# A change to a kernel

A Trainium2 kernel in raw Bass. Each change is traced through the code before it is run; then its result is given, and at the end why.

## The inputs

From the reference program:

~~~python
D_MODEL = 1024
BATCH = 1
SEQ = 256
DEPTH = 2
N_MIXERS = 2
N_META = 16
GDN_HEADS = 8
GDN_HEAD_DIM = 128
GDN_WIDTH = GDN_HEADS * GDN_HEAD_DIM
GDN_CONV = 4
CHUNK = 64
META_PAD = (-N_META) % CHUNK
SC_WIDTH = D_MODEL
SC_CONV = 3
D_FF = 2816
FFN_CONV = 3
N_LAYERS_A = (DEPTH + 1) // 2
N_LAYERS_B = DEPTH // 2
ALPHA = (2.0 * DEPTH) ** 0.25
BETA_INIT = (8.0 * DEPTH) ** -0.25
LN_EPS = 1e-5
RMS_EPS = 1e-6
L2_EPS = 1e-6
Q_BLOCK = 128
P_DIM = 256
MLA_HEADS = 8
MLA_NOPE = 64
MLA_ROPE = 32
MLA_V = 64
Q_LORA = 256
KV_LORA = 256
ROPE_BASE = 10000.0
SB_HEADS = 8
SB_DIM = 64
FOX_HEADS = 16
FOX_DIM = 64
D_FF_2 = ((-(-8 * D_MODEL // 3)) + 255) // 256 * 256
DEEPNORM_ALPHA = (2.0 * DEPTH) ** 0.25
DEEPNORM_BETA = (8.0 * DEPTH) ** -0.25
N_EVEN = (DEPTH + 1) // 2
N_ODD = DEPTH // 2
IN_A = Q_LORA + KV_LORA + MLA_ROPE
IN_B = 3 * SB_HEADS * SB_DIM
IN_C = 3 * FOX_HEADS * FOX_DIM + FOX_HEADS
MIX_A = MLA_HEADS * MLA_V + SB_HEADS * SB_DIM
def setup_inputs(seed=0):
    out = dict(first_inputs(seed))
    for name, value in second_inputs(seed + 1).items():
        if name != "x":
            out[name + "_2"] = value
    return out
def setup_inputs(seed=0):
    import zlib
    import numpy as np
    out = dict(_drawn_inputs(seed))
    spreads = {}
    factors = {'a_norm': 8.0, 'a_q_norm_2': 8.0, 'a_kv_norm_2': 8.0, 'ple_b_gate_2': 8.0}
    for name, (base, spread) in spreads.items():
        noise = np.random.default_rng([zlib.crc32(name.encode()), seed]).standard_normal(out[name].shape)
        drawn = base * np.exp(spread * noise) if base else spread * noise
        out[name] = __import__('jax').numpy.asarray(drawn.astype(out[name].dtype))
    for name, factor in factors.items():
        out[name] = (out[name] * factor).astype(out[name].dtype)
    return out
~~~

## The kernel

This version passes the check below. Parts that the changes do not touch are left out, as marked.

~~~python
from contextlib import ExitStack
import numpy as np
import concourse.bass as bass
from concourse import mybir
F32 = mybir.dt.float32
F32R = mybir.dt.float32r
ALU = mybir.AluOpType
ACT = mybir.ActivationFunctionType
AX = mybir.AxisListType.X
P = 128
D = 1024
KT = D // P
SEQ, META = 256, 16
L = SEQ + META
FF = 2816
FT = FF // P
HEADS_A = 8
CH = 128
PROB = 17
SUB = 16
ALPHA = 4.0 ** 0.25
RING = 4
# ... lines 23 to 28 left out
U = {}
NU = 0
for _n, _c in _SIZES:
    U[_n] = NU
# ... lines 33 to 69 left out
LAST_ORDER = [_last_order(n) for n in range(8)]
# ... lines 71 to 78 left out
def _bank_uses():
    names = ["gates", "decay1", "decay2", "decay3", "decay4", "mean", "ss_k", "rk"]
# ... lines 81 to 92 stand in the diff
SUB_BANKS = [(0, 1, 14), (2, 3, 10), (4, 5, 6), (7, 8, 9, 11, 12, 13)]
SUB_PLACE = {_j: (_b, PROB * sum(SUB - 1 - _i for _i in _js[:_n])) for _b, _js in enumerate(SUB_BANKS) for _n, _j in enumerate(_js)}
GROUPS = [slice(0, 6), slice(6, 12), slice(12, PROB)]
CHUNK = [slice(0, META), slice(META, META + CH), slice(META + CH, L)]
Q_PART = [slice(0, META + CH), slice(META + CH, L)]
PART = [slice(0, N_MIX - CH), slice(N_MIX - CH, N_MIX)]
def conv_unit(j):
    return U["kq"] + j if j < 12 else U["qv"] + j - 12
# ... lines 101 to 104 left out
def build(nc, w, h0, par, ca, cb, cs, pin, out):
    with ExitStack() as ctx:
        sems = {}
        def S(name):
            if name not in sems:
                sems[name] = ctx.enter_context(nc.semaphore(name))
            return sems[name]
        def sb(name, shape, dt=F32, where=ctx):
            return where.enter_context(nc.sbuf_tensor(name, shape, dt))
# ... lines 114 to 119 left out
        x_hi = sb("x_hi", [P, KT, L], F32R)
        x_lo = sb("x_lo", [P, KT, L], F32R)
# ... lines 122 to 148 left out
        with ExitStack() as gdn:
            con_g = sb("con_g", [P, NCA - 2 * P], where=gdn)
            kqv = sb("kqv", [P, 24, L], where=gdn)
# ... lines 152 to 158 left out
            packed = sb("packed", [P, 2, P], where=gdn)
# ... lines 160 to 170 left out
            col = sb("col", [P, 9, PROB], where=gdn)
            e_last = sb("e_last", [P, 8], where=gdn)
            masks = sb("masks", [P, 3, P], F32R, where=gdn)
# ... lines 174 to 180 stand in the diff
        av = sb("av", [P, 2, N_MIX])
# ... lines 182 to 217 left out
        with ExitStack() as fox:
# ... lines 219 to 221 left out
            dn = sb("dn", [P, SEQ], F32R, where=fox)
            yp_hi = sb("yp_hi", [P, KT, SEQ], F32R, where=fox)
            yp_lo = sb("yp_lo", [P, KT, SEQ], F32R, where=fox)
            v_f = sq[:, :, :].rearrange("p a n -> p (a n)")[:, 0:2048].rearrange("p (i g n) -> p i g n", i=2, g=2)
# ... lines 226 to 235 left out
        def v_banks(g):
            first = U["f_v"] + 2 * g
            return [acc[first % RING], acc[(first + 1) % RING]]
# ... lines 239 to 250 left out
        def was_read(eng, name):
            b, n = BANK_USE[name]
            eng.wait_ge(S(f"misc{b}_free"), n + 1)
# ... lines 254 to 257 left out
        def one_head(base, hd, sign=0):
# ... lines 259 to 263 left out
        def _(sp):
            sp.dma_start(raw[:, 0, :], w[0]).then_inc(S("raw0"), 16)
            for half in range(2):
                sp.dma_start(h[:, 4 * half:4 * half + 4, :], h0[:, 4 * half:4 * half + 4, :]).then_inc(S(f"h0_in{half}"), 16)
# ... lines 268 to 297 left out
        def _(pe):
# ... lines 299 to 302 left out
            def three(o, wh, wl, xh, xl, first, last):
                pe.matmul(o, wh, xh, start=first, stop=False)
                pe.matmul(o, wh, xl, start=False, stop=False)
                return pe.matmul(o, wl, xh, start=False, stop=last)
            def panels(u0, n, N, x_set=None, x=(x_hi, x_lo)):
                def body(u, s, j, x_before=None):
                    slot = s % RING
                    start_unit(u, s)
                    for k in range(KT):
                        if x_before is not None:
# ... lines 313 to 316 left out
                    mm.then_inc(S("unit_done"), 1)
# ... lines 318 to 324 stand in the diff
                    for q, u in enumerate((u0, u0 + 1)):
                        if i == 0:
                            pe.wait_ge(S("lo_ready"), u + 1)
                            pe.wait_ge(S("acc_used"), released + q if released < u0 else u0)
                            pe.wait_ge(S("x_hi"), hi + 1)
                        elif q == 0:
                            pe.wait_ge(S("x_hi"), hi + i + 1)
                        o = acc[u % RING][:, 0:N]
                        mm = pe.matmul(o, w_hi[:, u % RING, c], x[0][:, k, 0:N], start=(i == 0), stop=False)
                        if i == q == 0 and owed[0]:
# ... lines 335 to 340 stand in the diff
                    for u in (u0, u0 + 1):
                        mm = pe.matmul(acc[u % RING][:, 0:N], w_hi[:, u % RING, c], x[1][:, k, 0:N], start=False, stop=(i == KT - 1))
                        if i == KT - 1:
                            mm.then_inc(S("unit_done"), 1)
            def pair_by_tile(u0, N, x_set, x):
                for k in range(KT):
                    pe.wait_ge(S("x_ready"), X_LO_BEFORE[x_set] + k + 1)
                    c = slice(k * P, k * P + P)
                    for u in (u0, u0 + 1):
# ... lines 350 to 352 left out
                        if k == KT - 1:
                            mm.then_inc(S("unit_done"), 1)
# ... lines 355 to 358 left out
            def variance(n, N):
                pe.wait_ge(S("sq_sum"), n + 1)
                pe.matmul(misc[0][:, 0:N], C("ones"), hs[:, 0:N], start=True, stop=True).then_inc(S("ln_var"), 1)
# ... lines 362 to 367 left out
            def row_stage(n, N, operand):
# ... lines 369 to 379 left out
                def one(u, s, k):
# ... lines 381 to 383 left out
                    mm.then_inc(S("unit_done"), 1)
# ... lines 385 to 389 left out
                for k in range(3):
                    for m in DOWN_ORDER[4:]:
                        mm = three(*parts(u0 + k, u0 + k, k, m), k == 0, False)
                    mm.then_inc(S("unit_done"), 1)
# ... lines 394 to 402 left out
                for j, m in enumerate(LAST_ORDER[n]):
                    mm = three(*parts(u0 + nk - 2, u0 + nk - 2, nk - 2, m), False, False)
                    if j == KT - 1:
                        mm.then_inc(S("unit_done"), 1)
# ... lines 407 to 492 left out
            def decayed_q(b):
                o = take(f"qg{b}")
                for i in range(2):
                    mm = pe.matmul(o[:, 256 * i:256 * i + 256], one_head(64, 2 * b - 2 + i), two_parts(1, 64)[:, META:L], start=True, stop=True)
                mm.then_inc(filled(f"qg{b}"), 1)
# ... lines 498 to 566 left out
            for c in range(2):
                pe.transpose(o[:, 8 * c:8 * c + 8], gt[0:8, 2, CHUNK[c + 1]], C("ident", slice(0, 8), 8))
# ... lines 569 to 575 left out
            pe.wait_ge(S("own_set"), 1)
            pe.wait_ge(S("sub_in"), 16)
# ... lines 578 to 586 stand in the diff
                    first_product(lv, g)
                panels(qv + 4 * lv - 16, 4, L)
                for g in range(3):
                    second_products(lv, g)
                if lv == 4:
                    pe.wait_ge(S("kqv_silu"), 12)
                    grams(1, 0, 8, "kq1")
                    grams(2, 0, 8, "kq2")
                elif lv == 5:
                    pe.wait_ge(S("kqv_silu"), 16)
# ... lines 597 to 599 left out
            turned("kt0", [packed[:, 0, :]])
            turned("kt1", [kqv[:, hd, CHUNK[1]] for hd in heads_of(0)])
            pe.wait_ge(S("packed"), 2)
            turned("vt0", [packed[:, 1, :]])
            decayed_q(1)
            was_read(pe, "vt0")
            was_read(pe, "ty6.0")
            o = take("vn0")
            pe.matmul(o[:, 0:P], Y[:, 0, :], v_beta[:, 0, :], start=True, stop=True).then_inc(filled("vn0"), 1)
            decayed_q(2)
            turned("kt2", [kqv[:, hd, CHUNK[1]] for hd in heads_of(1)])
            for c in range(2):
                turned(f"vt{c + 1}", [kqv[:, 16 + hd, CHUNK[c + 1]] for hd in heads_of(0)])
            pe.wait_ge(S("v_spread"), 1)
            was_read(pe, "kt0")
            for i in range(2):
                o = take(f"s1.{i}")
# ... lines 617 to 632 stand in the diff
                was_read(pe, f"vn1.{i}")
                o = take(f"s2.{i}")
                for hd in heads_of(i):
                    mm = pe.matmul(o[:, quarter(hd)], k_dec[:, 1 + hd, :], v_new[:, hd, :], start=True, stop=True)
                mm.then_inc(filled(f"s2.{i}"), 1)
# ... lines 638 to 640 left out
            was_read(pe, "o0")
            for i in range(2):
                was_read(pe, f"o1.{i}")
# ... lines 644 to 670 left out
            def tokens(u0, tiles, xh, xl, banks):
                n = tiles // 2
                for j in range(n):
# ... lines 674 to 686 left out
                    mm.then_inc(S("unit_done"), 1)
            def four(u, xh, xl, banks):
                slot = u % RING
                pe.wait_ge(S("lo_ready"), u + 1)
                for m in range(4):
                    for k in range(2):
                        c = slice(k * 512 + m * P, k * 512 + m * P + P)
                        mm = pe.matmul(banks[m][:, 0:SEQ], w_hi[:, slot, c], xh[:, k, 0:SEQ], start=(k == 0), stop=False)
                        if owed[0]:
                            mm.then_inc(S("unit_done"), 1)
# ... lines 697 to 699 left out
                mm.then_inc(S("unit_done"), 1)
# ... lines 701 to 738 left out
            def softmax_heads(n, base, scores, v):
                def score(hd):
                    if base + hd >= 2:
                        pe.wait_ge(S("sm_max"), base + hd - 1)
                    scores(hd).then_inc(S("sm_scores"), 1)
                def turn(hd):
                    g = base + hd
# ... lines 746 to 752 left out
                def times_v(hd):
                    g = base + hd
# ... lines 755 to 762 stand in the diff
                    pe.matmul(ob[rows, 0:256], v(0, hd), pT[:, 0:256], start=True, stop=False)
# ... lines 764 to 772 left out
            def mla_scores(hd):
                pe.wait_ge(S("sm_max"), hd) if hd else pe.wait_ge(S("acc_used"), U["m_out"])
# ... lines 775 to 836 left out
            def ffn_and_ple(i, n, up, dn, proj, gate):
# ... lines 838 to 840 left out
                pe.wait_ge(S("acc_used"), dn + 2)
# ... lines 842 to 849 stand in the diff
            pair_by_tile(U["f_f"], SEQ, "ple", (yp_hi, yp_lo))
# ... lines 851 to 853 left out
            pe.wait_ge(S("acc_used"), U["f_v"] - 2)
            tokens(U["f_v"], KT, yp_hi, yp_lo, v_banks(0))
            pe.wait_ge(S("dn_ready"), 1)
            pe.wait_ge(S("sel_set"), 1)
            pe.wait_ge(S("acc_used"), U["f_v"])
            for hd in range(2):
                scores_fox(hd).then_inc(S("sm_scores"), 1)
            tokens(U["f_v"] + 4, KT, yp_hi, yp_lo, v_banks(1))
# ... lines 862 to 867 left out
        def _(act):
# ... lines 869 to 873 left out
            def row_mean(u, s):
                if s in ROW_BASE:
                    slot = loaded(u, s)
                    if ROW_BASE[s]:
                        act.wait_ge(S("w_mean"), u + (ROW_BASE[s] - s))
                    A(unused[:, :], raw[:, slot, :], ACT.Identity, scale=-1.0 / D, accum_out=negmean[:, slot:slot + 1]).then_inc(S("w_mean"), 1)
            def split(u, s):
                if s >= NU:
                    return
                slot = loaded(u, s)
                if s >= RING:
                    act.wait_ge(S("unit_done"), u - (RING - 1))
                if s in ROW_BASE:
                    act.wait_ge(S("w_mean"), u + (ROW_BASE[s] - s + 1))
                    A(w_hi[:, slot, :], raw[:, slot, :], ACT.Identity, bias=negmean[:, slot:slot + 1]).then_inc(S("hi_ready"), 1)
                else:
                    A(w_hi[:, slot, :], raw[:, slot, :], ACT.Copy).then_inc(S("hi_ready"), 1)
            def ahead(u, s):
                split(u + RING, s + RING)
                row_mean(u + (RING + 1), s + RING + 1)
            def layer_norm(n, N):
                u0, nk = U[ROWS[n]], ROW_UNITS[n]
                full = (nk - 8) // RING
                for j in range(2):
                    act.wait_ge(S("unit_done"), u0 + j + 1)
                    if j == 0:
                        g0 = PC[f"ln_b{n}"]
                        A(x_hi[:, :, N:N + 1], prm[:, g0:g0 + 8].unsqueeze(2), ACT.Copy).then_inc(S("b_hi"), 1)
# ... lines 902 to 906 left out
                if full:
                    with act.Fori(0, full) as i:
                        for b in range(RING):
                            act.wait_ge(S("unit_done"), i * RING + (u0 + 3 + b))
                            ahead(i * RING + (u0 + 2 + b), u0 + 2 + b)
                for j in range(2 + RING * full, nk - 2):
                    act.wait_ge(S("unit_done"), u0 + j + 1)
                    ahead(u0 + j, u0 + j)
                for j, m in enumerate(LAST_ORDER[n]):
                    act.wait_ge(S("acc_used"), u0 + j + 1 if j < KT - 1 else u0 + nk)
                    k = M_ORDER.index(m) if n == 4 else m
                    if nk == KT and k >= KT - 2:
                        act.wait_ge(S("unit_done"), u0 + k + 1)
                    A(x_hi[:, m, 0:N], r[:, m, 0:N], ACT.Copy, scale=par_col(f"ln_g{n}", m)).then_inc(S("x_hi"), 1)
                    A(sq[:, m, 0:N], r[:, m, 0:N], ACT.Square).then_inc(S("ln_sq"), 1)
                x_hi_n[0] += KT
                for j in range(nk - 2, nk):
                    act.wait_ge(S("unit_done"), u0 + j + 1)
# ... lines 925 to 939 left out
            for k in range(4):
                act.wait_ge(S(f"h0_in{k // 2}"), 16)
                A(x_hi[:, 2 * k:2 * k + 2, :], h[:, 2 * k:2 * k + 2, :], ACT.Copy).then_inc(S("x_hi"), 1)
# ... lines 943 to 951 left out
            act.wait_ge(S("unit_done"), 1)
# ... lines 953 to 964 left out
            def first_tap(j):
                u = conv_unit(j)
                act.wait_ge(S("unit_done"), u + 1)
                if j >= 2:
                    act.wait_ge(S("kqv_silu"), j - 1)
                A(conv_a[:, j % 2, :], acc[u % RING][:, 0:L], ACT.Copy, scale=one_of(j * 4 + 3, "a_conv")).then_inc(S("tap0"), 1)
                if j < 23:
# ... lines 972 to 981 stand in the diff
            def conv_units(j0, n):
# ... lines 983 to 986 left out
            act.dma_start(T[:, 0:SUB - 1, :], cs).then_inc(S("sub_in"), 16)
# ... lines 988 to 1016 left out
            def z_unit(u, i):
                act.wait_ge(S("unit_done"), u + 1)
# ... lines 1019 to 1023 left out
            for n in range(5):
                o = bank_of(act, f"xb{n}")
                m = min(4, PROB - 4 * n)
                A(X[:, 4 * n:4 * n + m, :], o[:, 0:P * m].rearrange("p (a n) -> p a n", a=m), ACT.Copy).then_inc(freed(f"xb{n}"), 1)
            conv_units(12, 12)
            def scaled(name, dst, kind, which):
                o = bank_of(act, name)
                for i, (j, p) in enumerate(which):
                    a = A(dst[:, j, :], o[:, P * i:P * i + P], ACT.Copy, scale=col[:, kind, p:p + 1])
# ... lines 1033 to 1038 stand in the diff
            scaled("vt0", v_beta, K_NORM, [(0, 0)])
            o = bank_of(act, "vn0")
            A(v_new0, o[:, 0:P], ACT.Copy).then_inc(freed("vn0"), 1)
            keys(1)
            o = bank_of(act, "s1.0")
            A(state1[:, 0:4, :], o[:, :].rearrange("p (a n) -> p a n", a=4), ACT.Copy).then_inc(freed("s1.0"), 1)
            o = bank_of(act, "o0")
# ... lines 1046 to 1051 stand in the diff
            def new_values(c):
                for i in range(2):
# ... lines 1054 to 1058 left out
            bank_of(act, "ss_q0")
            was_read(act, "o0")
            A(sq[:, :, 0:META - OFF_MIX], kqv[:, 0:8, OFF_MIX:META], ACT.Square)
            for i in range(2):
                o = bank_of(act, f"o1.{i}")[:, :].rearrange("p (a n) -> p a n", a=4)
                A(sq[:, 4 * i:4 * i + 4, META - OFF_MIX:PART[0].stop], o, ACT.Square)
                A(kqv[:, 4 * i:4 * i + 4, CHUNK[1]], o, ACT.Copy).then_inc(freed(f"o1.{i}"), 1)
# ... lines 1066 to 1072 left out
            A(x_hi[:, :, PART[0]], r[:, :, PART[0]], ACT.Copy).then_inc(S("x_hi_early"), 1)
            for i in range(2):
                act.wait_ge(S("o_gated"), i + 2)
                A(x_hi[:, 4 * i:4 * i + 4, PART[1]], r[:, 4 * i:4 * i + 4, PART[1]], ACT.Copy).then_inc(S("x_hi"), 4)
# ... lines 1077 to 1081 left out
            def up_phase(u0, N, conv):
                base = ups[0] * FT
                cbase = sum(up_conv[:ups[0]]) * FT
                def pair(u, s, j, last=False):
# ... lines 1086 to 1088 left out
                    act.wait_ge(S("unit_done"), u + 1)
                    split(u + RING, s + RING)
                    act.wait_ge(S("ffn_tu"), jb + 1)
                    if conv is not None:
                        M = N - 2
                        A(cv[:, par, 0:M], tu[:, par, 0:M], ACT.Copy, scale=par_col(conv, j * 3)).then_inc(S("ffn_tap0"), 1)
                        row_mean(u + (RING + 1), s + RING + 1)
                        if last:
                            act.wait_ge(S("unit_done"), u + 2)
# ... lines 1098 to 1103 left out
                    if not last:
                        act.wait_ge(S("unit_done"), u + 2)
# ... lines 1106 to 1128 left out
            def b_tile(u, s, j):
# ... lines 1130 to 1134 left out
                act.wait_ge(S("unit_done"), u + 2)
# ... lines 1136 to 1162 left out
            def x3_high(k):
# ... lines 1164 to 1169 left out
                a.then_inc(S("x_hi"), 1)
            for j in range(5):
                u = U["m_in"] + j
                act.wait_ge(S("unit_done"), u + 1)
# ... lines 1174 to 1190 left out
            for j in range(8):
                u = U["m_sbqk"] + j
                act.wait_ge(S("unit_done"), u + 1)
# ... lines 1194 to 1211 left out
            for j in range(4):
                u = U["m_sbv"] + j
                act.wait_ge(S("unit_done"), u + 1)
# ... lines 1215 to 1218 left out
            act.wait_ge(S("unit_done"), U["m_ukn"] + 1)
            split(U["m_out"], U["m_out"])
            for j in range(2):
                u = U["m_uq"] + j
                act.wait_ge(S("unit_done"), u + 1)
# ... lines 1224 to 1234 left out
            def softmax_heads(n, base, ob):
                for hd in range(n):
                    g = base + hd
                    if hd >= 2:
# ... lines 1239 to 1244 stand in the diff
                act.wait_ge(S("sm_turned"), g + 1)
# ... lines 1246 to 1252 left out
            def o_high(m, ob, pvs):
                act.wait_ge(S("pv_done"), pvs)
                A(x_hi[:, ob + m, 0:SEQ], acc[m % 4][:, 0:SEQ], ACT.Copy).then_inc(S("x_hi"), 1)
# ... lines 1256 to 1267 left out
            def mla_high(m):
                act.wait_ge(S("pv_done"), 2 * m + 2)
                A(x_hi[:, m, 0:SEQ], acc[2 + m % 2][:, 0:SEQ], ACT.Copy).then_inc(S("x_hi"), 1)
# ... lines 1271 to 1285 left out
            def sb_high(m):
                act.wait_ge(S("sb_pv"), 2 * m + 2)
                A(x_hi[:, 4 + m, 0:SEQ], acc[m % 2][:, 0:SEQ], ACT.Copy).then_inc(S("x_hi"), 1)
            sb_soft(0)
            act.wait_ge(S("unit_done"), U["m_ukv"] + 1)
# ... lines 1291 to 1312 left out
            def y_copy(k):
                act.wait_ge(S("ple_h"), k + 1)
                A(yp_hi[:, k, 0:SEQ], h[:, k, 0:SEQ], ACT.Copy).then_inc(S("x_hi"), 1)
            def ffn_and_ple(i, n, up, dn, proj, gate):
# ... lines 1317 to 1320 left out
                for j in range(2):
                    u = proj + j
                    act.wait_ge(S("unit_done"), u + 1)
# ... lines 1324 to 1333 left out
                for m in range(KT):
                    u = gate + m
                    act.wait_ge(S("unit_done"), u + 1)
# ... lines 1337 to 1354 left out
            act.wait_ge(S("unit_done"), u + 1)
            A(fl[0:16, 0, :], acc[u % RING][0:16, 0:SEQ], ACT.Identity, bias=prm[0:16, PC["b_f"]:PC["b_f"] + 1]).then_inc(S("acc_used"), 1)
            ahead(u, u)
            for j in range(16):
                u = U["f_qk"] + j
                act.wait_ge(S("unit_done"), u + 1)
# ... lines 1361 to 1374 left out
                elif j == 2:
                    act.wait_ge(S("f_act"), 1)
                    A(fl[0:16, 1, :], fl[0:16, 1, :], ACT.Exp, scale=-1.0).then_inc(S("f_act"), 1)
                elif j == 3:
                    act.wait_ge(S("f_act"), 2)
                    A(fl[0:16, 1, :], fl[0:16, 1, :], ACT.Ln, bias=1.0).then_inc(S("f_act"), 1)
                elif j == 9:
                    act.wait_ge(S("dcum"), 1)
                    act.wait_ge(S("fox_zero"), 1)
# ... lines 1384 to 1399 stand in the diff
            ffn_and_ple(1, 7, U["up3"], U["down3"], U["proj1"], U["gate1"])
        @block.vector
        def _(dve):
# ... lines 1403 to 1409 left out
            def split(u, s):
                if s >= NU:
                    return
                slot = s % RING
                dve.wait_ge(S("hi_ready"), u + 1)
                if s in ROW_BASE:
                    V.scalar_tensor_tensor(out=w_lo[:, slot, :], in0=raw[:, slot, :], scalar=negmean[:, slot:slot + 1], in1=w_hi[:, slot, :].bitcast(F32), op0=ALU.add, op1=ALU.subtract).then_inc(S("lo_ready"), 1)
                else:
                    V.tensor_tensor(w_lo[:, slot, :], raw[:, slot, :], w_hi[:, slot, :].bitcast(F32), ALU.subtract).then_inc(S("lo_ready"), 1)
            def ahead(u, s):
                split(u + RING - 1, s + RING - 1)
            def layer_norm(n, N, off):
# ... lines 1422 to 1440 left out
                def low(j):
                    m = LAST_ORDER[n][j]
                    dve.wait_ge(S("x_hi"), x_hi_n[0] + j + 1)
                    V.scalar_tensor_tensor(out=x_lo[:, m, 0:N], in0=r[:, m, 0:N], scalar=par_col(f"ln_g{n}", m), in1=x_hi[:, m, 0:N].bitcast(F32), op0=ALU.mult, op1=ALU.subtract).then_inc(S("x_ready"), 1)
# ... lines 1445 to 1460 left out
            def times_rstd(o, u, s, N):
                dve.wait_ge(S("unit_done"), u + 1)
# ... lines 1463 to 1470 left out
            for k in (0, 2):
                dve.wait_ge(S("x_hi"), k // 2 + 1)
                V.tensor_tensor(x_lo[:, k:k + 2, :], h[:, k:k + 2, :], x_hi[:, k:k + 2, :].bitcast(F32), ALU.subtract).then_inc(S("x_ready"), 4)
# ... lines 1474 to 1487 left out
            def conv(j):
                taps(j)
                ahead(conv_unit(j), conv_unit(j))
            def taps(j):
                u = conv_unit(j)
                a, c = acc[u % RING], conv_a[:, j % 2, :]
                dve.wait_ge(S("tap0"), j + 1)
                for n in range(1, 4):
                    if n > 1:
                        dve.wait_ge(S("taps"), j * 2 + (n - 1))
                    v = V.scalar_tensor_tensor(out=c[:, n:L], in0=a[:, 0:L - n], scalar=one_of(j * 4 + (3 - n), "a_conv"), in1=c[:, n:L], op0=ALU.mult, op1=ALU.add)
                    v.then_inc(S("taps" if n < 3 else "taps_done"), 1)
# ... lines 1500 to 1505 stand in the diff
            link(V.tensor_tensor(gt[low, 2, :], gt[low, 2, :], gt[low, 1, :], ALU.add))
            link(V.tensor_scalar(gt[low, 2, :], gt[low, 2, :], exp_a[low, :], -1.0, ALU.mult, ALU.mult))
# ... lines 1508 to 1524 stand in the diff
                link(V.tensor_copy(hi, src))
                return V.tensor_tensor(lo, src, hi.bitcast(F32), ALU.subtract)
            def of_heads(kind):
                return col[:, kind, 1:PROB].rearrange("p (h c) -> p c h", c=2)
# ... lines 1529 to 1544 left out
            V.tensor_scalar(last_g[64:72, :], con[64:72, CA["ident"] + 64:CA["ident"] + 72], rows_b[64:72, CHUNK[1].stop - 1:CHUNK[1].stop], None, ALU.mult).then_inc(S("rk_set"), 1)
# ... lines 1546 to 1599 left out
            for g in (0, 2):
                n = GROUPS[g].stop - GROUPS[g].start
                V.tensor_tensor(by_block(Y[:, GROUPS[g], :]), y_own[:, GROUPS[g], :].unsqueeze(2).to_broadcast([P, n, 8, SUB]), block_of(n), ALU.mult).then_inc(S("y_set"), 1)
# ... lines 1603 to 1616 left out
            for lv in LEVELS:
                for g in range(3):
                    masked(lv, g)
                for j in range(4 * lv - 4, 4 * lv - 1):
                    conv(j)
                if lv == 6:
                    taps(4 * lv - 1)
                for g in range(3):
# ... lines 1625 to 1633 stand in the diff
                    with_decay(2, "kq2", QK)
                elif lv == 5:
                    with_decay(0, "kq0", QK)
                    with_decay(3, "kq3", QK)
                    with_decay(4, "kq4", QK)
            def decayed(b):
                o = bank_of(dve, f"qg{b}")
                q = kqv[:, 8 + 2 * b - 2:8 + 2 * b, META:L]
                V.tensor_tensor(q, q, o[:, :].rearrange("p (a n) -> p a n", a=2), ALU.mult).then_inc(freed(f"qg{b}"), 1)
            def values(v):
# ... lines 1644 to 1647 left out
            def q_sums(part):
                o = bank_of(dve, f"ss_q{part}")
                cols = Q_PART[part]
                V.tensor_scalar(q_eps[:, cols], o[top, 0:cols.stop - cols.start], 1e-6 * P, 1e-12 * P, ALU.mult, ALU.add).then_inc(freed(f"ss_q{part}"), 1)
            decayed(1)
            decayed(2)
            was_read(dve, "vn0")
            V.tensor_tensor(v_wide, v_new0.unsqueeze(1).to_broadcast([P, 8, P]), C("heads").unsqueeze(2).to_broadcast([P, 8, P]), ALU.mult).then_inc(S("v_spread"), 1)
            dve.wait_ge(S("k_norm"), 1)
            values(1)
# ... lines 1658 to 1665 stand in the diff
                for i in range(2):
                    for v in (3, 4) if i else (1, 2):
                        was_read(dve, f"vt{v}")
                    o = bank_of(dve, f"ks{c}.{i}")
                    for n, hd in enumerate(range(4 * i, 4 * i + 4)):
                        p = problem(hd, c - 1)
# ... lines 1672 to 1683 stand in the diff
                for n, hd in enumerate(range(4 * i, 4 * i + 4)):
                    v = V.scalar_tensor_tensor(out=state2[:, hd, :], in0=state1[:, hd, :], scalar=e_last[:, hd:hd + 1], in1=o[:, P * n:P * n + P], op0=ALU.mult, op1=ALU.add)
                v.then_inc(freed(f"s2.{i}"), 1)
            residual(2)
            was_read(dve, "ss_q0")
# ... lines 1689 to 1701 left out
            for i in range(2):
                was_read(dve, f"o1.{i}")
# ... lines 1704 to 1709 stand in the diff
                V.scalar_tensor_tensor(out=r[:, 4 * i:4 * i + 4, PART[1]], in0=acc[i][:, :].rearrange("p (a n) -> p a n", a=4), scalar=par_col("a_norm", 0), in1=z_gate[:, 4 * i:4 * i + 4, PART[1]],
                                       op0=ALU.mult, op1=ALU.mult).then_inc(S("o2_scaled"), 1)
            for i, hds in enumerate((slice(0, 3), slice(3, 6), slice(6, 8))):
                n = PART[0].stop * (hds.stop - hds.start)
# ... lines 1714 to 1720 stand in the diff
            dve.sem_inc(S("o_gated"), 1)
            one_over_rows(1)
            dve.wait_ge(S("x_hi_early"), 1)
            V.tensor_tensor(x_lo[:, :, PART[0]], r[:, :, PART[0]], x_hi[:, :, PART[0]].bitcast(F32), ALU.subtract)
# ... lines 1725 to 1728 left out
            for i in range(2):
                x_hi_n[0] += 4
                dve.wait_ge(S("x_hi"), x_hi_n[0])
                V.tensor_tensor(x_lo[:, 4 * i:4 * i + 4, PART[1]], r[:, 4 * i:4 * i + 4, PART[1]], x_hi[:, 4 * i:4 * i + 4, PART[1]].bitcast(F32), ALU.subtract).then_inc(S("x_ready"), 4)
            ups = [0]
            def up_phase(u0, N, conv):
                base = ups[0] * FT
                cbase = sum(up_conv[:ups[0]]) * FT
                def second_half(gate, u, s, j):
                    times_rstd(gate, u + 1, s + 1, N).then_inc(S("ffn_tg"), 1)
                    dve.wait_ge(S("ffn_tg"), j + (base + 1))
                    dve.sem_inc(S("acc_used"), 1)
                def pair(u, s, j, last=False):
                    par = (s - u0) // 2 % 2
                    M = N - 2 if conv is not None else N
                    t, gate = tu[:, par, :], tg[:, par, :]
                    times_rstd(t, u, s, N).then_inc(S("ffn_tu"), 1)
                    dve.wait_ge(S("ffn_tu"), j + (base + 1))
                    dve.sem_inc(S("acc_used"), 1)
                    if conv is not None:
# ... lines 1749 to 1757 left out
                        V.scalar_tensor_tensor(out=c, in0=t[:, 1:N - 1], scalar=par_col(conv, j * 3 + 1), in1=c, op0=ALU.mult, op1=ALU.add).then_inc(S("ffn_tap1"), 1)
                        dve.wait_ge(S("ffn_tap1"), j + (cbase + 1))
                        V.scalar_tensor_tensor(out=c, in0=t[:, 2:N], scalar=par_col(conv, j * 3 + 2), in1=c, op0=ALU.mult, op1=ALU.add).then_inc(S("ffn_taps"), 1)
# ... lines 1761 to 1765 left out
                    dve.wait_ge(S("ffn_silu"), j + (base + 1))
                    dve.wait_ge(S("a_ready"), j + (base + 1))
                    V.scalar_tensor_tensor(out=av[:, par, 0:M], in0=gate[:, N - M:N], scalar=gate[:, N:N + 1], in1=sl[:, par, 0:M], op0=ALU.add, op1=ALU.mult).then_inc(S("ffn_product"), 1)
# ... lines 1769 to 1780 left out
            def y_low(k):
                x_hi_n[0] += 1
                dve.wait_ge(S("x_hi"), x_hi_n[0])
# ... lines 1784 to 1788 left out
                dve.sem_inc(S("acc_used"), 1)
# ... lines 1790 to 1792 left out
                dve.sem_inc(S("acc_used"), 1)
# ... lines 1794 to 1803 left out
                dve.sem_inc(S("acc_used"), 1)
# ... lines 1805 to 1883 left out
                V.scalar_tensor_tensor(out=lo[odd, g + 1, :], in0=o[64:128, 0:SEQ], scalar=c, in1=hi[64:128, g + 1, :].bitcast(F32), op0=ALU.mult, op1=ALU.subtract).then_inc(S("acc_used"), 1)
# ... lines 1885 to 2020 left out
            for j in range(16):
# ... lines 2022 to 2031 left out
                V.scalar_tensor_tensor(out=lo[odd, g + 1, :], in0=o[64:128, 0:SEQ], scalar=c, in1=hi[64:128, g + 1, :].bitcast(F32), op0=ALU.mult, op1=ALU.subtract).then_inc(S("acc_used"), 1)
# ... lines 2033 to 2041 left out
                elif j == 10:
                    dve.wait_ge(S("dn_hi"), 1)
                    V.tensor_tensor(dn[32:48, :], fl[0:16, 4, :], dn[0:16, :].bitcast(F32), ALU.subtract).then_inc(S("dn_ready"), 1)
# ... lines 2045 to 2056 left out
        def _(pool):
            pool.sem_inc(S("a_ready"), 2)
            G = nc.gpsimd
            def squares(n, N):
                order = LAST_ORDER[n]
                for j in range(1, KT):
# ... lines 2063 to 2065 left out
                    G.tensor_tensor(hs[:, 0:N], (sq[:, order[0]] if j == 1 else hs)[:, 0:N], sq[:, order[j], 0:N], ALU.add).then_inc(S("sq_added"), 1)
# ... lines 2067 to 2076 left out
            def add_up(c, j, N):
                if j:
                    pool.wait_ge(S("h_added"), 7 * c + j)
                a = G.tensor_tensor(hs[:, 0:N], (hs if j else h[:, 0])[:, 0:N], h[:, j + 1, 0:N], ALU.add)
                a.then_inc(S("h_added"), 1)
                if j == KT - 2:
                    pool.wait_ge(S("h_added"), 7 * c + 7)
                    pool.sem_inc(S("h_sum"), 1)
# ... lines 2085 to 2093 left out
            def low_parts(i, n, N, M):
                for j in range(FT):
# ... lines 2096 to 2103 left out
                    for a in range(2 * j - KT, min(2 * j - KT + 2, KT - 1)) if KT // 2 <= j < KT else ():
                        add_up(2 * i + 1, a, N)
                    if 13 <= j < 13 + KT:
                        centre(2 * i + 1, j - 13, N)
            for half in range(2):
                pool.wait_ge(S(f"h0_in{half}"), 16)
# ... lines 2110 to 2117 stand in the diff
            G.tensor_copy(masks[:, 1, :], C("causal"))
            G.tensor_copy(pick[:, :], C("pick"))
            G.tensor_copy(masks[:, 2, :], C("meta")).then_inc(S("masks_set"), 1)
# ... lines 2121 to 2126 stand in the diff
            was_read(pool, "ss_k")
            def square_q(j):
                pool.wait_ge(S("kqv_silu"), 8 + j + 1)
                G.tensor_tensor(sq[:, j, :], kqv[:, 8 + j, :], kqv[:, 8 + j, :], ALU.mult).then_inc(S("q_squared"), 1)
            for j in range(3):
                square_q(j)
            for b in range(5):
                ps = slice(4 * b - 3, 4 * b + 1) if b else slice(0, 1)
                was_read(pool, f"kk{b}")
# ... lines 2136 to 2145 left out
            G.tensor_tensor(by_block(Y[:, GROUPS[1], :]), y_own[:, GROUPS[1], :].unsqueeze(2).to_broadcast([P, 6, 8, SUB]), block_of(6), ALU.mult).then_inc(S("y_mid_set"), 1)
            pool.wait_ge(S("y_set"), 2)
# ... lines 2148 to 2150 left out
                square_q(j)
# ... lines 2152 to 2158 stand in the diff
            for k in range(KT):
                G.tensor_tensor(h[:, k, 0:N_FFN0], r[:, k, 0:N_FFN0], rstd[:, 0:N_FFN0], ALU.mult).then_inc(S("ln_h1"), 1)
# ... lines 2161 to 2196 left out
            for n in range(2):
# ... lines 2198 to 2203 left out
                if n == 0:
# ... lines 2205 to 2208 left out
                    G.memset(dn[:, :].bitcast(F32), 0.0).then_inc(S("fox_zero"), 1)
# ... lines 2210 to 2252 left out
    for hd in range(16):
# ... lines 2254 to 2320 left out
def _parameters(v):
# ... lines 2322 to 2325 left out
    conv = v["a_conv"][0]
# ... lines 2327 to 2366 left out
~~~

## The check

Each version is built for the chip and then run in the instruction-level simulator with its race detector on. The run must end, and the outputs must be finite and agree with the reference within bounds. A version can fail by a data race, a semaphore race, a deadlock, NaN or inf, wrong values, a read of memory that it has not written, or a refusal by the build. The simulator fills memory that was never written with NaN and refuses most reads of bytes that still belong to an earlier tile. The race detector takes semaphore waits and drains, with what follows from them, as order. Queue order serves between TensorE's matmuls and transposes, except in the row-tile case below; on another engine it does not order a compute instruction's write after an earlier compute instruction's read, whatever the distance. It also counts as data races, when nothing orders them, two engines on one PSUM bank and 32-partition quadrant, reads included; two matmuls from different row tiles of one tiling mode into one bank and quadrant; and two Pool instructions in which different Q7 cores both read or both write the same 16 partitions, the cores being counted from each operand's start partition. A wait on an engine's compute instruction covers its earlier compute instructions. Most reads of SBUF or PSUM bytes last written under another tensor's name are refused, padding included.

## Change 1, to the kernel above

~~~diff
--- before.py
+++ after.py
@@ -81,12 +81,12 @@
     names += [f"kk{b}" for b in range(5)]
     names += [f"u{b}" for b in range(4)] + [f"xb{n}" for n in range(5)]
     extra = {4: ["kq1", "kq2"], 5: ["kq0", "kq3", "kq4"],
-             6: ["kt0", "kt1", "vt0", "qg1", "vn0", "qg2", "kt2", "vt1", "vt2", "s1.0", "s1.1", "o0", "qg3", "qg4", "vt3", "vt4"]}
+             6: ["kt0", "kt1", "vt0", "qg1", "vn0", "qg2", "kt2", "vt1", "vt2", "s1.0", "s1.1", "o0", "vt3", "vt4"]}
     for lv in LEVELS:
         names += [f"mx{lv}.{g}" for g in range(3)]
         names += [f"{n}{lv}.{g}" for g in range(3) for n in (("xt", "ty") if lv < 6 else ("ty",))]
         names += extra[lv]
-    names += ["ks1.0", "ks1.1", "ss_q0", "vn1.0", "vn1.1", "o1.0", "o1.1", "s2.0", "s2.1"]
+    names += ["ks1.0", "ks1.1", "qg3", "qg4", "ss_q0", "vn1.0", "vn1.1", "o1.0", "o1.1", "s2.0", "s2.1"]
     names += ["ks2.0", "ks2.1", "ss0", "vn2.0", "vn2.1", "ss_q1", "sp0.0", "sp0.1", "sp0.2", "ss1", "sp1.0", "sp1.1"]
     return {n: (i % 4, i // 4) for i, n in enumerate(names)}
 BANK_USE = _bank_uses()
@@ -174,7 +174,7 @@
             state1, state2 = E[:, 0:8, :], E[:, 8:16, :]
             v_new, v_new0, v_wide = T[:, 0:8, :], T[:, 16, :], T[:, 8:16, :]
             scratch = X[:, :, :].rearrange("p a n -> p (a n)")
-            e_own, y_own = [scratch[:, 272 * i:272 * i + 272].rearrange("p (a n) -> p a n", n=SUB) for i in range(2)]
+            e_own, y_own = [scratch[:, i:i + 272].rearrange("p (a n) -> p a n", n=SUB) for i in (0, PROB * P - 272)]
             BETA, NEG_G, TO_END, E_G, SS, K_SCALE, K_DEC, K_NORM, NEG_E = range(9)
         cv = sb("cv", [P, 2, N_MIX])
         sl = sb("sl", [P, 2, N_MIX])
@@ -318,7 +318,7 @@
                 if x_set is not None:
                     body(u0, u0, 0, X_LO_BEFORE[x_set])
                 units(pe, u0 + (x_set is not None), n - (x_set is not None), body)
-            def first_pair(u0, N, x_set, order, released, x=(x_hi, x_lo)):
+            def first_pair(u0, N, x_set, order, released, x=(x_hi, x_lo), between=None):
                 hi, lo = X_HI_BEFORE[x_set], X_LO_BEFORE[x_set]
                 for i, k in enumerate(order):
                     c = slice(k * P, k * P + P)
@@ -335,6 +335,8 @@
                             mm.then_inc(S("unit_done"), 1)
                             owed[0] = 0
                         pe.matmul(o, w_lo[:, u % RING, c], x[0][:, k, 0:N], start=False, stop=False)
+                    if i == 2 and between is not None:
+                        variance(*between)
                 for i, k in enumerate(order):
                     pe.wait_ge(S("x_ready"), lo + i + 1)
                     c = slice(k * P, k * P + P)
@@ -578,9 +580,13 @@
             for b in range(4):
                 sub_rows(b)
             panels(z0 + 5, 3, L)
-            pe.wait_ge(S("y_set"), 2)
-            pe.wait_ge(S("y_mid_set"), 1)
             for n in range(5):
+                if n == 0:
+                    pe.wait_ge(S("y_set"), 1)
+                elif n == 1:
+                    pe.wait_ge(S("y_mid_set"), 1)
+                elif n == 3:
+                    pe.wait_ge(S("y_set"), 2)
                 turned(f"xb{n}", [Y[:, p, :] for p in range(4 * n, min(4 * n + 4, PROB))])
             for lv in LEVELS:
                 for g in range(3):
@@ -617,16 +623,18 @@
                 pe.matmul(o[:, 0:512], k_dec[:, 0, :], v_wide[:, 4 * i:4 * i + 4, :], start=True, stop=True).then_inc(filled(f"s1.{i}"), 1)
             o = take("o0")
             pe.matmul(o[:, 0:P], v_new0, QK[:, 0, :], start=True, stop=True).then_inc(filled("o0"), 1)
-            decayed_q(3)
-            decayed_q(4)
             for c in range(2):
                 turned(f"vt{c + 3}", [kqv[:, 16 + hd, CHUNK[c + 1]] for hd in heads_of(1)])
             k_times_state(1, state1)
+            decayed_q(3)
+            decayed_q(4)
             pe.wait_ge(S("q_squared"), 8)
             square_sums("ss_q0", Q_PART[0])
             for g in range(1, 3):
                 was_read(pe, f"ty6.{g}")
             solved(1)
+            for b in range(1, 5):
+                was_read(pe, f"qg{b}")
             now = q_times_state(1, state1)
             for i in range(2):
                 was_read(pe, f"kt{i + 1}")
@@ -755,8 +763,8 @@
                     pe.wait_ge(S("sm_turned_copied"), g + 1)
                     rows = slice(64 * (hd % 2), 64 * (hd % 2) + 64)
                     ob = acc[(hd // 2) % 4]
-                    if hd == 0:
-                        pe.wait_ge(S("acc_used"), U["f_out"] if base else U["m_out"])
+                    if hd in (0, 2):
+                        pe.wait_ge(S("acc_used"), U["f_out"] - (4 if hd == 0 else 0))
                     if hd % 2 == 0 and hd >= 8:
                         pe.wait_ge(S("o_split"), o_base[0] + hd // 2 - 3)
                     pT = probT[:, g % 2, :]
@@ -842,8 +850,7 @@
                 four(proj, p_hi[:, i], p_lo[:, i], proj_out(gate, 0))
                 pe.wait_ge(S("acc_used"), dn + 4)
                 four(proj + 1, p_hi[:, i], p_lo[:, i], proj_out(gate, 1))
-                first_pair(gate, SEQ + 2, f"ln{n}", LAST_ORDER[n], dn + 5)
-                variance(n, SEQ)
+                first_pair(gate, SEQ + 2, f"ln{n}", LAST_ORDER[n], dn + 5, between=(n, SEQ))
                 pe.wait_ge(S("acc_used"), gate)
                 panels(gate + 2, 6, SEQ + 2)
             ffn_and_ple(0, 5, U["up2"], U["down2"], U["proj0"], U["gate0"])
@@ -972,10 +979,6 @@
                     split(u + RING, u + RING)
                     if j < 22:
                         row_mean(u + (RING + 1), u + RING + 1)
-                else:
-                    row_mean(u + RING, u + RING)
-                    split(u + RING, u + RING)
-                    row_mean(u + (RING + 1), u + RING + 1)
             def silu(j):
                 act.wait_ge(S("taps_done"), j + 1)
                 A(kqv[:, j, :], conv_a[:, j % 2, :], ACT.Silu).then_inc(S("kqv_silu"), 1)
@@ -1033,6 +1036,8 @@
                 a.then_inc(freed(name), 1)
             def keys(i):
                 scaled(f"kt{i + 1}", k_dec, K_DEC, [(1 + hd, problem(hd, 0)) for hd in range(4 * i, 4 * i + 4)])
+            act.wait_ge(S("kqv_silu"), 24)
+            A(packed[:, 1, :].rearrange("p (a n) -> p a n", a=8), kqv[:, 16:24, CHUNK[0]], ACT.Copy).then_inc(S("packed"), 1)
             scaled("kt0", k_dec, K_DEC, [(0, 0)])
             keys(0)
             act.wait_ge(S("k_norm"), 1)
@@ -1046,6 +1051,10 @@
             meta = o[:, 0:P].rearrange("p (a n) -> p a n", a=8)[:, :, OFF_MIX:META]
             A(kqv[:, 0:8, OFF_MIX:META], meta, ACT.Copy).then_inc(freed("o0"), 1)
             act.preload_act_table_set("sqrt_and_others")
+            last = conv_unit(23)
+            row_mean(last + RING, last + RING)
+            split(last + RING, last + RING)
+            row_mean(last + RING + 1, last + RING + 1)
             def deviation_of(part):
                 act.wait_ge(S("o_var"), part + 1)
                 A(o_rows[:, PART[part]], o_rows[:, PART[part]], ACT.Sqrt).then_inc(S("o_std"), 1)
@@ -1239,6 +1248,10 @@
                         exponents(g)
                     if hd >= 1:
                         after(g - 1, hd - 1, ob)
+                    if hd == 1:
+                        values_copied(1)
+                    elif hd == 4:
+                        ahead(U["f_v"] + 7, U["f_v"] + 7)
                 after(base + n - 1, n - 1, ob)
                 o_high(n // 2 - 1, ob, pv(base + n))
             def after(g, hd, ob):
@@ -1384,16 +1397,21 @@
                     A(dn[0:16, :], fl[0:16, 4, :], ACT.Copy).then_inc(S("dn_hi"), 1)
                 elif j == 10:
                     mean_read(6, SEQ)
+            def values_copied(g):
+                act.wait_ge(S("unit_done"), U["f_v"] + 4 * g + 4)
+                act.wait_ge(S("acc_used"), U["f_v"] + 4 * g)
+                for half in range(2):
+                    A(v_f[:, half, g, :], v_banks(g)[half][:, :], ACT.Copy).then_inc(S("acc_used"), 2)
             for g in range(2):
                 for j in range(4):
                     u = U["f_v"] + 4 * g + j
-                    act.wait_ge(S("unit_done"), u + 1)
-                    ahead(u, u)
+                    if g == 0 or j < 3:
+                        act.wait_ge(S("unit_done"), u + 1)
+                        ahead(u, u)
                     if g == 1 and j < 2:
                         exponents(8 + j)
-                act.wait_ge(S("acc_used"), U["f_v"] + 4 * g)
-                for half in range(2):
-                    A(v_f[:, half, g, :], v_banks(g)[half][:, :], ACT.Copy).then_inc(S("acc_used"), 2)
+                if g == 0:
+                    values_copied(0)
             softmax_heads(16, 8, 0)
             x_hi_n[0] += 8
             layer_norm(6, SEQ)
@@ -1500,6 +1518,7 @@
                 dve.wait_ge(S("taps_done"), j + 1)
                 dve.sem_inc(S("acc_used"), 1)
             ahead(U["ba"], U["ba"])
+            ahead(conv_unit(0), conv_unit(0))
             dve.wait_ge(S("gate_act"), 5)
             link(V.tensor_scalar(gt[low, 2, :], ba[low, 0:L], one_of(0, "dt_bias")[low], 0.0, ALU.add, ALU.max))
             dve.sem_inc(S("acc_used"), 1)
@@ -1508,17 +1527,19 @@
             for c in range(3):
                 v = V.tensor_tensor_scan(gt[low, 0, CHUNK[c]], C("ones", low, CHUNK[c].stop - CHUNK[c].start), gt[low, 2, CHUNK[c]], 0.0, ALU.mult, ALU.add)
             link(v)
-            conv(0)
+            taps(0)
+            ahead(conv_unit(1), conv_unit(1))
             V.tensor_copy(rows_a[64:96, :], gt[64:96, 0, :])
             V.tensor_copy(rows_r[64:96, 0, :], gt[64:96, 0, :])
             for c in range(3):
                 v = V.tensor_scalar(rows_a[96:128, CHUNK[c]], gt[96:128, 0, CHUNK[c]], -1.0, gt[96:128, 0, CHUNK[c].stop - 1:CHUNK[c].stop], ALU.mult, ALU.add)
             link(v)
             V.tensor_tensor(rows_r[96:128, 0, :], gt[64:96, 0, :], rows_r[64:96, 0, :].bitcast(F32), ALU.subtract).then_inc(S("g_parts"), 1)
-            conv(1)
+            taps(1)
+            ahead(conv_unit(2), conv_unit(2))
             dve.wait_ge(S("gate_act"), 6)
             spread(wide_a, slice(0, P), rows_a).then_inc(S("rows_set"), 1)
-            conv(2)
+            taps(2)
             conv(3)
             def halves(dst, i, base, src):
                 hi, lo = rows_r[base:base + 8, i, dst], rows_r[base + 32:base + 40, i, dst]
@@ -1625,9 +1646,7 @@
                     if lv < 6:
                         updated(lv, g, "xt", X, 0)
                     updated(lv, g, "ty", Y, 1)
-                if lv == 6:
-                    ahead(conv_unit(23), conv_unit(23))
-                else:
+                if lv < 6:
                     conv(4 * lv - 1)
                 if lv == 4:
                     with_decay(1, "kq1", QK)
@@ -1658,8 +1677,6 @@
             values(2)
             o = bank_of(dve, "s1.1")
             V.tensor_copy(state1[:, 4:8, :], o[:, :].rearrange("p (a n) -> p a n", a=4)).then_inc(freed("s1.1"), 1)
-            decayed(3)
-            decayed(4)
             values(3)
             values(4)
             def residual(c):
@@ -1672,12 +1689,15 @@
                         v = V.scalar_tensor_tensor(out=v_beta[:, p, :], in0=o[:, P * n:P * n + P], scalar=col[:, NEG_E, p:p + 1], in1=v_beta[:, p, :], op0=ALU.mult, op1=ALU.add)
                     v.then_inc(freed(f"ks{c}.{i}"), 1)
             residual(1)
+            decayed(3)
+            decayed(4)
             q_sums(0)
             for i in range(2):
                 taps_of = prm[:, PC[f"f_conv{i}"]:PC[f"f_conv{i}"] + 3 * FT].rearrange("p (j n) -> p j n", n=3)
                 total = fsum[:, i * FT:i * FT + FT]
                 link(V.tensor_tensor(total, taps_of[:, :, 0], taps_of[:, :, 1], ALU.add))
                 link(V.tensor_tensor(total, total, taps_of[:, :, 2], ALU.add))
+            ahead(conv_unit(23), conv_unit(23))
             was_read(dve, "s1.0")
             for i in range(2):
                 o = bank_of(dve, f"s2.{i}")
@@ -1704,6 +1724,7 @@
             was_read(dve, "o0")
             link(V.scalar_tensor_tensor(out=r[:, :, PART[0]], in0=kqv[:, 0:8, OFF_MIX:CHUNK[1].stop], scalar=par_col("a_norm", 0), in1=z_gate[:, :, PART[0]], op0=ALU.mult, op1=ALU.mult))
             one_over_rows(0)
+            q_sums(1)
             for i in range(2):
                 dve.wait_ge(S("o2_done"), i + 1)
                 dve.wait_ge(S("o_squared"), i + 1)
@@ -1714,7 +1735,6 @@
                 o = bank_of(dve, f"sp0.{i}")
                 v = V.tensor_tensor(r[:, hds, PART[0]], r[:, hds, PART[0]], o[:, 0:n].rearrange("p (a n) -> p a n", n=PART[0].stop), ALU.mult)
                 v.then_inc(freed(f"sp0.{i}"), 1)
-            q_sums(1)
             was_read(dve, "ss_q1")
             variance_rows(1)
             was_read(dve, "sp0.2")
@@ -2110,8 +2130,6 @@
             for k in (4, 6):
                 pool.wait_ge(S("x_hi"), k // 2 + 1)
                 G.tensor_tensor(x_lo[:, k:k + 2, :], h[:, k:k + 2, :], x_hi[:, k:k + 2, :].bitcast(F32), ALU.subtract).then_inc(S("x_low"), 1)
-            for j in range(KT - 1):
-                add_up(0, j, L)
             pool.wait_ge(S("con_in"), 16)
             pool.wait_ge(S("con_g_in"), 16)
             G.tensor_copy(masks[:, 0, :], C("ident"))
@@ -2121,6 +2139,9 @@
             for j in range(HEADS_A):
                 pool.wait_ge(S("kqv_silu"), j + 1)
                 G.tensor_tensor(sq[:, j, :], kqv[:, j, :], kqv[:, j, :], ALU.mult).then_inc(S("k_squared"), 1)
+                for a in (2 * j, 2 * j + 1) if j < 4 else ():
+                    if a < KT - 1:
+                        add_up(0, a, L)
             def pack(i, j0):
                 G.tensor_copy(packed[:, i, :].rearrange("p (a n) -> p a n", a=8), kqv[:, j0:j0 + 8, CHUNK[0]]).then_inc(S("packed"), 1)
             pack(0, 0)
@@ -2152,7 +2173,6 @@
             for j in range(KT):
                 centre(0, j, L)
             pool.wait_ge(S("kqv_silu"), 24)
-            pack(1, 16)
             squares(0, N_MIX)
             low_parts(0, 0, N_MIX, N_FFN0)
             squares(1, N_FFN0)
~~~

### Trace

1. The hunks in order.
 - `_bank_uses`: `qg3`, `qg4` move from the level 6 list to after `ks1.1`. The misc bank and use number of the names in between shift.
 - `e_own`, `y_own`: columns 0:272 and 1904:2176 of X. `y_own` was at 272:544.
 - `first_pair`: gains `between`, a variance matmul into `misc[0]` after i == 2.
 - `xb` transposes: the waits on `y_set` and `y_mid_set` are spread over n.
 - PE: `decayed_q(3)`, `decayed_q(4)` move after `k_times_state(1)`, and `was_read` of qg1 to qg4 is added.
 - PE `times_v`: waits at heads 0 and 2.
 - PE `ffn_and_ple` passes `between`.
 - ACT: the unit work after conv 23 moves after `o0`. The pack of the v heads moves from Pool to ACT. `values_copied(1)` and `ahead(f_v+7)` move into the softmax loop.
 - DVE: several `ahead` calls move, `decayed(3)`, `decayed(4)` move after `residual(1)`, and `q_sums(1)` moves forward.
 - Pool: `add_up(0, ...)` moves into the k-squares loop, and `pack(1, 16)` goes.

2. Bank table against take order. PE now takes `o0, vt3, vt4, ks1.0, ks1.1, qg3, qg4, ss_q0, vn1.0, vn1.1`, the same as the new list. With `o0` at index a, qg3 is a+5 and its predecessor in the bank is vt3 (a+1). qg4 follows vt4, vn1.1 (a+9) follows qg3, and o1.0 follows qg4. DVE frees in the order `values(3)`, `values(4)`, `residual(1)`, `decayed(3)`, `decayed(4)`, `q_sums(0)`. That is also the take order, so no cycle forms. Could `q_times_state(1)` read q before DVE has multiplied it? The new loop `was_read(pe, f"qg{b}")` for b = 1..4 closes this.

3. Does the later q multiply disturb Pool's squares of q? `square_q` reads the unmultiplied q, and the DVE write only moves later. `ss_q0` still waits for `q_squared` 8 and reads sq, not q.

4. Scratch inside X. X holds 17 * 128 = 2176 columns. xb0 copies into 0:512, xb1 into 512:1024, xb2 into 1024:1536, xb3 into 1536:2048, xb4 into 2048:2176. `y_own` at 1904:2176 is first touched by xb3.
 - xb0 reads Y[0:4], in group 0:6 from DVE, with `y_set` 1.
 - xb1 reads Y[4:8], which spans groups 0 and 1, with `y_mid_set` 1. xb2 reads Y[8:12], in the same middle group.
 - xb3 reads Y[12:16], in group 2, with `y_set` 2.
 - Before xb3 is filled, all three readers of `y_own` have finished, and ACT reaches X only through the filled bank.
 - `e_own` at 0:272 is overwritten by xb0 after `y_set` 1 only. A DVE reader before the first Y product, or a PE reader, is covered. The lines that read `e_own` are left out, so a Pool reader cannot be excluded from print. This stays a small residue.

5. Variance inside `first_pair`. It waits for `sq_sum` n+1, which needs all eight ACT squares. Those wait on `acc_used` up to `u0 + nk`, increments that follow from the down stage already issued by PE. The owed `unit_done` is paid in `four(proj, ...)`, before `first_pair`, so no cycle is seen. `misc[0]` could still hold a down output, but the eighth square comes after the wait for `u0 + nk`, so these are read. The gate groups open in acc sit in other banks, so the start flag clears nothing of theirs: the Trainium skill's PSUM page limits the clear to the bank and quadrants written. `proj_out` is left out. The old variance also came before the wait on `acc_used` gate, but after all the low-part waits.

6. `times_v`. Does MLA call this helper and now wait for a fox count? ACT's `mla_high` reads `acc[2 + m % 2]`, while this helper writes `acc[(hd // 2) % 4]`, bank 0 for the first head. MLA must therefore have its own code, and the wait on `m_out` is in `mla_scores`.
 For fox, `f_out - 4` equals `f_v + 4`, reached after ACT copies group 0. Head 0 writes acc[0]. It is safe unless group 1 owns acc[0], that is unless `f_v % 4` is 1 or 2. `_SIZES` is left out. The next wait stands at head 2 (bank 1), which fits group 1 owning banks 1 and 2, with `f_v % 4` = 3. Heads 8 to 15 read v group 1 only after the wait of head 2.

7. Does PE at head 2 wait for ACT while ACT waits for PE? ACT reaches `values_copied(1)` at hd == 1, after `after(8, 0)`, which waits for `sm_turned` 9, the turn of head 0. It then needs `unit_done` f_v+8, from tokens issued before the softmax. Neither printed wait needs a PV of head 2. `ahead(f_v+7)` at hd == 4 splits f_out+3. DVE's `ahead(f_v+7)` splits f_v+10, whose high half came from ACT's `ahead(f_v+6)`. This closes.

8. Units after conv 23. ACT at j = 21 does the mean of last+3, at j = 22 the split of last+3. Now after `o0` it does mean last+4, split last+4, mean last+5. The count order of `w_mean` and `hi_ready` is kept. DVE's moved `ahead(conv_unit(23))` splits last+3 and needs `hi_ready` last+4, supplied at j = 22. It does not depend on ACT's moved calls.

9. Early DVE aheads. With kq next after ba, `ahead(ba)` splits kq+2 and `ahead(conv_unit(0))` splits kq+3, whose high half is ACT's split of ba+4. That ACT line is left out. It would hang only if ACT placed it behind DVE's gate result. `ahead(conv_unit(1))` after `taps(0)` needs the split of kq+4 in `first_tap(0)`. `ahead(conv_unit(2))` needs that of `first_tap(1)`, whose tap `taps(1)` already awaited. `conv(3)` then continues with kq+6, and no unit is skipped.

10. `packed`. Pool increments once, ACT once. Could ACT's increment meet a wait for 1? ACT packs after xb4, and PE filled xb1 onward after `y_mid_set`, a Pool instruction later than `pack(0, 0)`. The two increments are ordered. The source heads 16 to 23 are ACT's own silu outputs, and the wait for 24 precedes the copy. vt0 waits for 2.

11. Pool sums. j = 0..3 runs a = 0,1 / 2,3 / 4,5 / 6, seven adds, with `h_added` waits 1..6 and then 7. `h_sum` now needs `kqv_silu` 4. PE's mean matmul is left out. It stands after decay4 and before ss_k, and ss_k needs all eight k silus. A mean matmul placed before PE's units kq to kq+3 would hang. The exact place is unseen.

12. `q_sums(1)` before the o2 products: PE takes ss_q1 before sp0.0 in the list, and its predecessor is ks2.1, freed by `residual(2)`. Before `o_squared` overwrites part 1 of sq, PE must have read it for ss_q1. So DVE waiting for ss_q1 first adds nothing that the next waits did not imply. The write goes to other columns of `q_eps` than part 0.

13. Weighing. No printed line gives a certain fault. The candidates are a race on acc[0] at fox head 0, a hang through `h_sum` or the early split, and a Pool read of `e_own`. Each rests on unseen lines, while the visible waits are consistently adapted. The riskiest new access is the xb3 copy over `y_own`, closed by `pe.wait_ge(S("y_set"), 2)` together with the earlier `y_mid_set`. The forecast is a pass.

Verdict before the run: it passes the check (chance of passing: 77 in 100).

### Result

The version failed with a data race.

~~~text
RaceCondition: Single-core race (core 0)
WRITE(kqv) without proper synchronization with prior op READ(kqv) which is Pool instruction #42, but this WRITE is only synchronized with Pool instructions through #41.
Prior Instruction I-14635 :  PL TensorTensor wait:S[kqv_silu]>=13 out=[dt.float32@sq_set+1088:[[2176, 128], [1, 272]]] in=[dt.float32@kqv_set+3264:[[6528, 128], [1, 272]], dt.float32@kqv_set+3264:[[6528, 128], [1, 272]]] op=AluOpType.mult  update:S[q_squared]++1
Current Instruction I-12158 : DVE TensorTensor wait:S[misc3_filled]>=17 out=[dt.float32@kqv_set+3280:[[6528, 128], [272, 2], [1, 256]]] in=[dt.float32@kqv_set+3280:[[6528, 128], [272, 2], [1, 256]], dt.float32@bank7_set:[[512, 128], [1, 512]]] op=AluOpType.mult  update:S[misc3_free]++1
~~~

## Trying a fix

The read is Pool's `square_q(4)`: offset 3264 is 12 * 272, head 12 of `kqv`, and 1088 is row 4 of `sq`. The DVE write starts at 3280 = 3264 + 16 and covers heads 12 and 13 from META, so it is `decayed(3)`, waiting for `qg3` through `misc3_filled`. Step 3 took a later write for an ordered one. The order used to come from `pack(1, 16)`, which stood on Pool after the squares: PE's `pe.wait_ge(S("packed"), 2)` covered them, and each `qg` matmul passed that on to DVE. With the pack on ACT, Pool's share of `packed` is `pack(0, 0)`, before the q squares. The later `q_squared` wait comes after `qg3` and `qg4`. A repair needs the squares finished before those banks are filled. Raising PE's existing wait covers heads 12 to 15 and keeps the pack on ACT.

~~~diff
--- before.py
+++ after.py
@@ -627,7 +627,7 @@
                 turned(f"vt{c + 3}", [kqv[:, 16 + hd, CHUNK[c + 1]] for hd in heads_of(1)])
             k_times_state(1, state1)
+            pe.wait_ge(S("q_squared"), 8)
             decayed_q(3)
             decayed_q(4)
-            pe.wait_ge(S("q_squared"), 8)
             square_sums("ss_q0", Q_PART[0])
             for g in range(1, 3):
~~~

PE now sees all eight q squares before it fills `qg3` or `qg4`, so `decayed(3)` and `decayed(4)` inherit that order through the filled banks. No count or bank place changes. Pool's squares need earlier silus and `y_set`, neither of which waits for these matmuls, so no cycle is seen. Heads 8 to 11 drew no report before this write. The remaining risk is a later fault from the fox waits or from another order that the Pool pack supplied. Chance of passing: 75 in 100.

The patched version passed the check.

The run confirms that waiting for eight squares before `qg3` ends the race; the patched version was not run on a chip. The patch cures the fault and keeps the change. It is stricter than the race requires, and so is the sentence that a repair needs the squares finished before those banks are filled. Each square must be finished only before DVE overwrites its head, and the heads of `qg3` need six squares. A wait for `q_squared` on DVE before `decayed(3)` and `decayed(4)` would give that order too. `decayed(1)` and `decayed(2)` show no `q_squared` wait: `y_mid_set` covers squares 0 to 2, while the place of square 3, which reads head 11, is left out. The print alone does not show that order; the check found no race there.

## Why change 1 failed

By the check's rule, a wait on an engine's compute instruction covers its earlier compute instructions. Before the change, Pool's second `packed` increment therefore protected the q reads from DVE's overwrite. A count of 2 that ACT completes carries no order for Pool's reads that no wait of ACT covers, such as `square_q(4)` here.

The Trainium skill's overview calls engines independent and unsynchronized access to the same memory a real hazard. On a chip a late square would take the decayed q into the norm (not run).

The trace in hindsight. Step 3 went wrong. It asked the right question and closed it with "the DVE write only moves later" and "`ss_q0` still waits for `q_squared` 8". Moving later on DVE's queue orders nothing against Pool. The second wait belongs to PE and in the changed code stood after both `decayed_q(3)` and `decayed_q(4)`, too late to order their DVE writes.

Step 10 checked the count of `packed`, the order of its two increments and who writes the source. It did not ask what Pool's increment, placed behind the squares, had carried to PE and on to DVE. The removed line `pack(1, 16)` after `pool.wait_ge(S("kqv_silu"), 24)`, set beside `pe.wait_ge(S("packed"), 2)` before `decayed_q(1)`, would have shown it.

Step 13's "No printed line gives a certain fault" falls with these. Its candidates on `acc[0]`, `h_sum`, the early split and `e_own` are not addressed by the raised wait, and the patched version passed, so the check found none of them.

To carry over. When an instruction that increments a semaphore moves to another engine, the count may still be met while the order it carried is lost. List the old engine's earlier reads and writes that the wait used to cover, and check that some other order still puts each read before a later overwrite, and each write before a later read or overwrite.
